# A change to a kernel

A Trainium2 kernel in raw Bass. Each change is traced through the code before it is run; then its result is given, and at the end why.

## The inputs

From the reference program:

~~~python
D_MODEL = 1024
BATCH = 1
SEQ = 256
DEPTH = 2
GLA_HEADS = 4
GLA_DK = 32
GLA_DV = 64
GLA_LOWRANK = 16
GLA_GATE_TAU = 16.0
MOBA_HEADS = 8
MOBA_HD = 64
MOBA_BLOCK = 256
MOBA_TOPK = 3
MOBA_QCHUNK = 128
ROT_DIM = MOBA_HD // 4
ROPE_THETA = 500000.0
HGRN_HEADS = 4
HGRN_DK = 64
HGRN_DV = 64
LIN_CHUNK = 16
GLA_KW = GLA_HEADS * GLA_DK
GLA_VW = GLA_HEADS * GLA_DV
MOBA_W = MOBA_HEADS * MOBA_HD
HGRN_KW = HGRN_HEADS * HGRN_DK
HGRN_VW = HGRN_HEADS * HGRN_DV
MIX_WIDTH = GLA_VW + MOBA_W + HGRN_VW
IN_SPLITS = (GLA_KW, GLA_KW, GLA_VW, GLA_VW, GLA_LOWRANK,
             MOBA_W, MOBA_W, MOBA_W,
             HGRN_KW, HGRN_KW, HGRN_VW, HGRN_VW)
IN_COLS = sum(IN_SPLITS)
MOE_GROUPS = 4
MOE_EXPERTS_PER_GROUP = 4
MOE_N_EXPERTS = MOE_GROUPS * MOE_EXPERTS_PER_GROUP
MOE_TOPK = 2
MOE_FF = 512
NORM_EPS = 1e-6
kernel_name = 'hymba_style_gla_moba_hgrn2_hmoe'
_drawn_inputs = setup_inputs
def setup_inputs(seed: int = 0) -> dict:
    key = jax.random.key(seed)
    ks = jax.random.split(key, 17)
    f32 = jnp.float32
    nrm = lambda k, shape, s: jax.random.normal(k, shape, f32) * s
    gain = lambda k, shape: 1.0 + 0.02 * jax.random.normal(k, shape, f32)
    return {
        'x': nrm(ks[0], (BATCH, SEQ, D_MODEL), 1.0),
        'attn_norm_g': gain(ks[1], (DEPTH, D_MODEL)),
        'w_in': nrm(ks[2], (DEPTH, D_MODEL, IN_COLS), D_MODEL ** -0.5),
        'gla_gk_w2': nrm(ks[3], (DEPTH, GLA_LOWRANK, GLA_KW), GLA_LOWRANK ** -0.5),
        'gla_gk_b': nrm(ks[4], (DEPTH, GLA_KW), 0.1),
        'gla_norm_g': gain(ks[5], (DEPTH, GLA_DV)),
        'moba_qnorm_g': gain(ks[6], (DEPTH, MOBA_HD)),
        'moba_knorm_g': gain(ks[7], (DEPTH, MOBA_HD)),
        'hgrn_lb_param': nrm(ks[8], (DEPTH, HGRN_KW), 1.0),
        'hgrn_norm_g': gain(ks[9], (DEPTH, HGRN_DV)),
        'w_out': nrm(ks[10], (DEPTH, MIX_WIDTH, D_MODEL), MIX_WIDTH ** -0.5),
        'ffn_norm_g': gain(ks[11], (DEPTH, D_MODEL)),
        'w_router_group': nrm(ks[12], (DEPTH, D_MODEL, MOE_GROUPS), D_MODEL ** -0.5),
        'w_router_expert': nrm(ks[13], (DEPTH, D_MODEL, MOE_N_EXPERTS), D_MODEL ** -0.5),
        'w_exp_gate': nrm(ks[14], (DEPTH, MOE_N_EXPERTS, D_MODEL, MOE_FF), D_MODEL ** -0.5),
        'w_exp_up': nrm(ks[15], (DEPTH, MOE_N_EXPERTS, D_MODEL, MOE_FF), D_MODEL ** -0.5),
        'w_exp_down': nrm(ks[16], (DEPTH, MOE_N_EXPERTS, MOE_FF, D_MODEL), MOE_FF ** -0.5),
    }
def setup_inputs(seed=0):
    import zlib
    import numpy as np
    out = dict(_drawn_inputs(seed))
    spreads = {}
    factors = {'moba_qnorm_g': 4.238, 'moba_knorm_g': 6.873}
    for name, (base, spread) in spreads.items():
        noise = np.random.default_rng([zlib.crc32(name.encode()), seed]).standard_normal(out[name].shape)
        drawn = base * np.exp(spread * noise) if base else spread * noise
        out[name] = __import__('jax').numpy.asarray(drawn.astype(out[name].dtype))
    for name, factor in factors.items():
        out[name] = (out[name] * factor).astype(out[name].dtype)
    return out
~~~

## The kernel

This version passes the check below. Parts that the changes do not touch are left out, as marked.

~~~python
from contextlib import ExitStack
import numpy as np
import concourse.bass as bass
from concourse import mybir
F32 = mybir.dt.float32
U32 = mybir.dt.uint32
I32 = mybir.dt.int32
ALU = mybir.AluOpType
ACT = mybir.ActivationFunctionType
AX = mybir.AxisListType
P = 128
D_MODEL = 1024
SEQ = 256
DEPTH = 2
NT = SEQ // P
KC = D_MODEL // P
LIN_HEADS = 8
# ... lines 18 to 20 left out
HEAD = 64
LIN_CHUNK = 16
MOBA_HEADS = 8
EXPERTS = 16
GROUPS = 4
FF = 512
FC = FF // P
EPS = 1e-6
GLA_TAU = 16.0
SLOTS = 64
ROUNDS = SEQ // SLOTS
PAIRS = EXPERTS // 2
# ... lines 33 to 36 left out
A_Q, A_K, A_V, A_G, A_LR, B_Q, B_K, B_V, C_Q, C_F, C_I, C_G = (
    0, 128, 256, 512, 768, 784, 1296, 1808, 2320, 2576, 2832, 3088)
IN_CHUNKS = [(C_Q, 512), (A_G, 272), (A_Q, 256), (B_Q, 512), (B_K, 512), (A_V, 256), (C_I, 512), (B_V, 512)]
LAST_UNIT = [1, 3, 4, 7, 9, 10, 12, 14]
# ... lines 41 to 46 stand in the diff
PG_ATT, PG_FFN, PG_ROUTER, P_GLA, P_QN, P_KN, P_HGRN, P_LB, P_GKB, P_W2 = 0, 8, 16, 24, 25, 26, 27, 28, 30, 31
NR = GROUPS + EXPERTS
P_WR = P_W2 + P
NPAR = P_WR + KC * NR
# ... lines 51 to 94 left out
    add("slot", np.tile(np.arange(SLOTS), (P, 1)))
# ... lines 96 to 113 left out
class Signal:
    def __init__(self, sem, per, ahead=0):
        self.sem, self.per, self.ahead = sem, per, ahead
    def by(self, ins, k=1):
        ins.then_inc(self.sem, k)
        return ins
    def at(self, base, n):
        return base * self.per + (n + self.ahead)
def build(nc, a, out):
    with ExitStack() as ctx:
        def sb(name, cols, dt=F32):
            return ctx.enter_context(nc.sbuf_tensor(name, [P, cols], dt))
        def view(t, off, *dims):
            n = int(np.prod(dims))
            v = t[:, off:off + n]
            if len(dims) == 2:
                v = v.rearrange("p (a b) -> p a b", a=dims[0])
            elif len(dims) == 3:
                v = v.rearrange("p (a b c) -> p a b c", a=dims[0], b=dims[1])
            return v
        ncst = sum(n for _, n in CONSTS.values())
        cst = sb("cst", ncst)
        par_all = sb("par_all", DEPTH * NPAR)
        ring = sb("ring", RING * RING_ELEMS)
# ... lines 138 to 151 stand in the diff
            return view(cst, off, *(dims or (n,)))
        ident, head_ones, all_ones, before, swap = (const(n) for n in ("ident", "head_ones", "all_ones", "before", "swap"))
        cos, sin, causal = const("cos"), const("sin"), const("causal")
        masks = const("masks", LEVELS, P)
        eps, one = const("eps"), const("one")
        x_tok = view(x_buf, 0, NT, D_MODEL)
        xn = view(n_buf, 0, NT, KC, P)
        mix_t = view(n_buf, 0, KC, SEQ)
        h_t = view(t_buf, 0, KC, SEQ)
        qf, kf, b_chunk, b_full = (view(lin_buf, i * 3 * SEQ, 3, SEQ) for i in range(4))
        gates = view(gate_buf, 0, 4, SEQ)
# ... lines 163 to 172 stand in the diff
        sq_qk = view(n_buf, 0, 2, 2 * SEQ)
        rs_qk = view(n_buf, 4 * SEQ, 2, 2 * SEQ)
        sq_lin = view(t_buf, 0, 2, 2 * SEQ)
        rs_lin = view(t_buf, 4 * SEQ, 2, 2 * SEQ)
# ... lines 177 to 181 left out
        xg = view(work, 0, KC, P)
        sel = view(work, 1024, NT, P)
        selw = view(work, 1280, NT, P)
        selw_t = view(work, 1536, SEQ)
        silu_g = view(work, 1792, FC, P)
        hid = view(work, 2304, FC, P)
# ... lines 188 to 194 stand in the diff
        lbt = small[:, 88:110]
        NCOL = 2 * PAIRS * ROUNDS + 4
        pos_r = view(small, 112, NT, NCOL)
        comb_r = view(small, 112 + NT * NCOL, NT, NCOL)
        def sem(name):
            return ctx.enter_context(nc.semaphore(name))
        def signal(name, per, ahead=0):
            return Signal(sem(name), per, ahead)
        s_ident, s_cst, s_par = sem("identity_in"), sem("constants_in"), sem("params_in")
        s_x = [sem(f"x_tile{t}_in") for t in range(NT)]
        s_prep = sem("params_prepared")
# ... lines 206 to 213 stand in the diff
        s_pj = signal("projected", 15)
# ... lines 215 to 224 left out
        s_st = signal("level_scores_taken", 4 * LEVELS)
# ... lines 226 to 232 stand in the diff
        s_lo = signal("linear_out", 2)
        s_lmix = signal("linear_mixed", 2)
# ... lines 235 to 238 left out
        s_mt = signal("moba_probs_transposed", 4)
        s_mtc = signal("moba_probs_t_copied", 4)
        s_mo = signal("moba_out", 4)
        s_moc = signal("moba_out_copied", 4)
        s_wo = signal("out_projected", OUT_CHUNKS)
# ... lines 244 to 251 stand in the diff
        s_lg = signal("router_logits", 1)
# ... lines 253 to 256 left out
        s_np = signal("pair_count", 1)
# ... lines 258 to 267 left out
        m_htc = signal("hidden_t_copied", 1)
# ... lines 269 to 280 stand in the diff
        xt_bank, lg_bank = (4, 6, 4, 6), (7, 5)
# ... lines 282 to 285 left out
        def _(sp):
            for t in range(NT):
                sp.dma_start(x_tok[:, t], a["x"][0, t * P:(t + 1) * P]).then_inc(s_x[t], 16)
            def chunk_used(l, j):
                if j < len(IN_CHUNKS):
# ... lines 291 to 337 stand in the diff
            sp.wait_ge(s_out, 16 * NT)
# ... lines 339 to 346 stand in the diff
            def transpose_tokens(l):
                for t in range(NT):
                    pe.wait_ge(s_xn.sem, s_xn.at(l, t + 1))
                    for half in range(2):
# ... lines 351 to 372 left out
            def level(l, n):
# ... lines 374 to 379 left out
                for hh in range(2):
                    for t in range(NT):
                        for i in range(4):
                            f, r0, r1 = head_rows(hh * 4 + i)
# ... lines 384 to 388 left out
            def cross(l):
# ... lines 390 to 392 left out
                for hh in range(2):
                    for i in range(4):
                        f, r0, r1 = head_rows(hh * 4 + i)
# ... lines 396 to 399 left out
            def weighted_values(bank, i, h, v0, scores):
                r0 = (h % 2) * HEAD
# ... lines 402 to 406 left out
            def square_sums(l, g):
# ... lines 408 to 414 left out
                elif g == 3:
                    pe.wait_ge(s_hs.sem, s_hs.at(l, 1))
# ... lines 417 to 420 left out
            def swap_halves(l, g):
# ... lines 422 to 425 left out
                elif g == 1:
                    pe.wait_ge(s_hs.sem, s_hs.at(l, 3))
# ... lines 428 to 432 left out
            def moba_scores(l, hp):
# ... lines 434 to 441 left out
                for i in range(2):
                    r0 = i * HEAD
                    q_, k_ = mq[r0:r0 + HEAD, hp, :], mk[r0:r0 + HEAD, hp, :]
                    bank = score_banks[hp].start + i
                    mm(banks[:, bank, 0:P], q_[:, 0:P], k_[:, 0:P], start=True, stop=True, tile_position=(r0, 0))
                    s_ms.by(mm(banks[:, bank, P:3 * P], q_[:, P:SEQ], k_[:, 0:SEQ], start=True, stop=True,
                               tile_position=(r0, 0)))
            def moba_transpose(l, hp):
# ... lines 450 to 452 left out
                elif hp == 2:
                    pe.wait_ge(s_hs.sem, s_hs.at(l, 6))
# ... lines 455 to 461 left out
            def moba_values(l, hp):
                pe.wait_ge(s_mtc.sem, s_mtc.at(l, hp + 1))
                if hp < 2:
                    pe.wait_ge(s_lmix.sem, s_lmix.at(l, hp + 1))
# ... lines 466 to 486 left out
            def router_logits(l, j):
                pe.wait_ge(s_xtc.sem, s_xtc.at(l, j + 1))
                wr = pcol(l, P_WR, KC * NR).rearrange("p (c n) -> p c n", n=NR)
                for c in (2 * j, 2 * j + 1):
                    for t in range(NT):
                        last = mm(banks[:, lg_bank[t], 0:NR], h_t[:, c, t * P:(t + 1) * P], wr[:, c, :],
                                  start=c == 0, stop=c == KC - 1)
# ... lines 494 to 500 stand in the diff
                units = [
# ... lines 502 to 517 left out
                ]
# ... lines 519 to 525 stand in the diff
                        pe.wait_ge(s_flow.sem, s_flow.at(l, 1))
                        pe.wait_ge(s_ev.sem, s_ev.at(l, 3))
                        pe.wait_ge(s_par, 16)
                    if u == 11:
                        pe.wait_ge(s_ev.sem, s_ev.at(l, 10))
                    if u == 12:
                        pe.wait_ge(s_hs.sem, s_hs.at(l, 2))
                    if u == 13:
                        pe.wait_ge(s_hs.sem, s_hs.at(l, 4))
                    if u == 14:
                        pe.wait_ge(s_mqk.sem, s_mqk.at(l, 2))
                    last = work_of(u)
                    s_pj.by(last)
# ... lines 539 to 562 left out
                project(13)
# ... lines 564 to 571 stand in the diff
                pe.wait_ge(s_st.sem, s_st.at(l, 4 * LEVELS))
# ... lines 573 to 583 left out
                moba_values(l, 0)
# ... lines 585 to 601 stand in the diff
                    if j >= 1:
# ... lines 603 to 611 left out
                mm(banks[:, 5, 0:16], before, chosen[:, 0], start=True, stop=True)
                mm(banks[:, 5, 16:32], all_ones, chosen[:, 0], start=True, stop=False)
# ... lines 614 to 623 stand in the diff
                    for t in range(NT):
# ... lines 625 to 652 stand in the diff
                    pe.wait_ge(m_h.sem, m_h.at(it, 1))
                    for c in range(FC):
                        last = nc.tensor.transpose(banks[:, 3, c * P:(c + 1) * P], hid[:, c, :], ident)
# ... lines 656 to 672 stand in the diff
                    for i in range(4):
                        t, nh = i // 2, i % 2
                        bank = (7, 2)[i % 2]
                        pe.wait_ge(m_yc.sem, m_yc.at(it, 2))
# ... lines 677 to 683 stand in the diff
            steps = [0]
            def link(ins):
# ... lines 686 to 692 stand in the diff
                    act.wait_ge(m_xadd.sem, m_xadd.at(base, 2 * t - 2))
                    s_ssq.by(fn(n_buf[:, t * D_MODEL:(t + 1) * D_MODEL], x_tok[:, t, :], ACT.Square, accum_out=ssq[:, t:t + 1]))
# ... lines 695 to 701 stand in the diff
            act.dma_start(par_all[:, :], a["params"]).then_inc(s_par, 16)
            act.dma_start(cst[:, EARLY:], a["consts"][:, EARLY:]).then_inc(s_cst, 16)
# ... lines 704 to 710 stand in the diff
                def copy_unit(u):
# ... lines 712 to 727 left out
                    elif u < 10:
                        dst, i = ((mq, 0), (mq, 2), (mk, 0), (mk, 2))[u - 6]
# ... lines 730 to 739 left out
                def level_decay(n):
                    act.wait_ge(s_dist.sem, s_dist.at(l, n))
                    link(fn(dist[n % 2], dist[n % 2], ACT.Abs))
                    s_fall.by(fn(fall[n % 2], dist[n % 2], ACT.Exp, scale=-1.0))
                def square_qk(g):
                    if g >= 2:
                        act.wait_ge(s_ss.sem, s_ss.at(l, g - 1))
# ... lines 747 to 758 stand in the diff
                link(fn(gk_e, gk_z, ACT.Abs))
                link(fn(gk_e, gk_e, ACT.Exp, scale=-1.0))
                s_gke.by(fn(gk_e, gk_e, ACT.Ln, bias=one))
# ... lines 762 to 768 left out
# ... lines 769 to 783 stand in the diff
                level_decay(8)
                for i in range(4):
                    act.wait_ge(s_sc.sem, s_sc.at(l, 4 * LEVELS + i + 1))
                    src = banks[:, 4 + i, 0:2 * P].rearrange("p (h i) -> p h i", h=2)
                    s_stx.by(fn(st_pair[:, :, i, P:2 * P], src, ACT.Copy))
                copy_unit(14)
                def moba_exp(hp):
                    act.wait_ge(s_mm.sem, s_mm.at(l, hp + 1))
                    for i in range(2):
                        bank = score_banks[hp].start + i
                        for qt in range(2):
                            c = 2 * i + qt
                            cols = slice(0, P) if qt == 0 else slice(P, 3 * P)
                            last = fn(prob[hp][:, i, cols], banks[:, bank, cols], ACT.Exp, bias=nb4[hp][:, c:c + 1],
                                      scale=HEAD ** -0.5, accum_out=sum4[hp][:, c:c + 1])
                    s_me.by(last)
                def copy_turned(hp):
                    act.wait_ge(s_mt.sem, s_mt.at(l, hp + 1))
                    if hp >= 2:
                        act.wait_ge(s_mo.sem, s_mo.at(l, hp - 1))
                    s_mtc.by(fn(prob_t[hp % 2], banks[:, turn_banks[hp], 0:3 * P], ACT.Copy))
                def copy_mixed(hp):
                    act.wait_ge(s_mo.sem, s_mo.at(l, hp + 1))
# ... lines 807 to 809 left out
                for g in range(2):
                    act.wait_ge(s_lo.sem, s_lo.at(l, g + 1))
# ... lines 812 to 819 stand in the diff
# ... lines 820 to 822 left out
                for j in range(OUT_CHUNKS):
                    for t in range(NT):
                        act.wait_ge(s_xa.sem, s_xa.at(l, NT * j + t + 1))
                        junk = work[:, (NT * j + t) * OUT_COLS:(NT * j + t + 1) * OUT_COLS]
                        s_pssq.by(fn(junk, x_tok[:, t, j * OUT_COLS:(j + 1) * OUT_COLS], ACT.Square,
                                     accum_out=ssq_part[:, t, j:j + 1]))
# ... lines 829 to 849 stand in the diff
                    m_htc.by(fn(hid_t, banks[:, 3, :].rearrange("p (c s) -> p c s", c=FC), ACT.Copy))
                    act.wait_ge(m_free.sem, m_free.at(it, RING))
                    for nh in range(2):
# ... lines 853 to 859 stand in the diff
            steps = [0]
            def link(ins):
                steps[0] += 1
                ins.then_inc(s_vec, 1)
                dve.wait_ge(s_vec, steps[0])
            def pc(c, n=1):
                return pcol(l, c, n)
            v.memset(small[:, 0:320], 0.0).then_inc(m_xadd.sem, m_xadd.ahead)
            v.memset(small[:, 320:640], 0.0).then_inc(m_free.sem, m_free.ahead)
            dve.wait_ge(m_xadd.sem, m_xadd.ahead)
            dve.wait_ge(m_free.sem, m_free.ahead)
            def prepare_params():
                lb_cols = [pcol(k, P_LB, 2) for k in range(DEPTH)]
                top, tot, part = lbt[:, 16:18], lbt[:, 18:20], lbt[:, 20:22]
# ... lines 874 to 897 left out
            base = 0
            for l in range(DEPTH):
# ... lines 900 to 907 stand in the diff
                for t in range(NT):
                    for half in range(2):
                        b = 2 * t + half
# ... lines 911 to 947 left out
                def take_scores(n):
                    mask = masks[:, n:n + 1, :].unsqueeze(1)
                    for i in range(4):
                        dve.wait_ge(s_sc.sem, s_sc.at(l, 4 * n + i + 1))
                        src = banks[:, 4 + i, :].rearrange("p (h t i) -> p h t i", h=2, t=NT)
                        dst = st_pair[:, :, i, :].rearrange("p h (k c) -> p h k c", k=3)[:, :, 0:3:2, :]
                        if n == 0:
                            s_st.by(v.tensor_tensor(dst, src, bc(mask, 2, NT, P), ALU.mult))
                        else:
                            dve.wait_ge(s_st.sem, s_st.at(l, 4 * (n - 1) + i + 1))
# ... lines 958 to 964 stand in the diff
# ... lines 965 to 995 left out
                def moba_max(hp):
                    dve.wait_ge(s_ms.sem, s_ms.at(l, 2 * hp + 2))
                    first = banks[:, score_banks[hp], 0:P]
# ... lines 999 to 1006 left out
                def moba_normalise(hp):
# ... lines 1008 to 1010 left out
                    v.tensor_tensor(prob[hp][:, :, 0:P], prob[hp][:, :, 0:P], bc(r[:, :, 0:1], 2, P), ALU.mult)
                    s_mp.by(v.tensor_tensor(prob[hp][:, :, P:3 * P], prob[hp][:, :, P:3 * P], bc(r[:, :, 1:2], 2, 2 * P), ALU.mult))
# ... lines 1013 to 1019 stand in the diff
                    dve.wait_ge(s_lmix.sem, s_lmix.at(l, g + 1))
# ... lines 1021 to 1034 left out
                        s_xa.by(v.tensor_tensor(xs, xs, banks[:, wo_bank[j], t * OUT_COLS:(t + 1) * OUT_COLS], ALU.add))
# ... lines 1036 to 1043 stand in the diff
                lg, le = logits[:, :, 0:GROUPS], logits[:, :, GROUPS:NR]
# ... lines 1045 to 1089 left out
                for r in range(ROUNDS):
                    link(v.tensor_scalar(pos_r[:, :, r * NE:(r + 1) * NE], slots_, -1.0 - r * SLOTS, None, ALU.add))
                    link(v.tensor_copy(comb_r[:, :, r * NE:(r + 1) * NE], comb))
                fullest, over = rt[:, 420:421], rt[:, 424:424 + ROUNDS - 1]
# ... lines 1094 to 1102 stand in the diff
                            pos = pos_r[:, t, bass.ds(c + e, 1)]
                            wgt = comb_r[:, t, bass.ds(c + e, 1)]
                            o = slice(e * SLOTS, (e + 1) * SLOTS)
                            v.tensor_scalar(sel[:, t, o], const("slot"), pos, None, ALU.is_equal)
                            last = v.tensor_scalar(selw[:, t, o], const("slot"), pos, wgt, ALU.is_equal, ALU.mult)
                    m_sel.by(last)
                def copy_gathered(half, value):
                    dve.wait_ge(m_g.sem, value)
                    g = pc(PG_FFN + 4 * half, 4).unsqueeze(2)
                    m_xg.by(v.tensor_tensor(xg[:, 4 * half:4 * half + 4, :], banks[:, half, :].rearrange("p (c s) -> p c s", c=4),
                                            bc(g, 4, P), ALU.mult))
# ... lines 1114 to 1123 stand in the diff
                    for half in range(2):
                        copy_gathered(half, m_g.at(it + l, 2 + half + 1))
                    for i in range(4):
                        t, nh = i // 2, i % 2
                        dve.wait_ge(m_z.sem, m_z.at(it, i + 1))
# ... lines 1129 to 1135 stand in the diff
    from concourse import mybir as _mybir
# ... lines 1137 to 1152 left out
~~~

## The check

Each version is built for the chip and then run in the instruction-level simulator with its race detector on. The run must end, and the outputs must be finite and agree with the reference within bounds. A version can fail by a data race, a semaphore race, a deadlock, NaN or inf, wrong values, a read of memory that it has not written, or a refusal by the build. The simulator fills memory that was never written with NaN and refuses most reads of bytes that still belong to an earlier tile. The race detector takes semaphore waits and drains, with what follows from them, as order. Queue order serves between TensorE's matmuls and transposes, except in the row-tile case below; on another engine it does not order a compute instruction's write after an earlier compute instruction's read, whatever the distance. It also counts as data races, when nothing orders them, two engines on one PSUM bank and 32-partition quadrant, reads included; two matmuls from different row tiles of one tiling mode into one bank and quadrant; and two Pool instructions in which different Q7 cores both read or both write the same 16 partitions, the cores being counted from each operand's start partition. A wait on an engine's compute instruction covers its earlier compute instructions. Most reads of SBUF or PSUM bytes last written under another tensor's name are refused, padding included.

## Change 1, to the kernel above

~~~diff
--- before.py
+++ after.py
@@ -41,6 +41,8 @@
 OUT_COLS = 256
 OUT_CHUNKS = D_MODEL // OUT_COLS
 RING = 6
+EXPERT_CHUNKS = [("w_exp_gate", 0), ("w_exp_gate", 1), ("w_exp_up", 1), ("w_exp_up", 0), ("w_exp_down", 0), ("w_exp_down", 1)]
+EXTRA = 3
 RING_ELEMS = 4096
 ATT_CHUNKS = len(IN_CHUNKS) + OUT_CHUNKS
 assert ATT_CHUNKS % RING == 0
@@ -138,14 +140,13 @@
         x_buf = sb("x_buf", NT * D_MODEL)
         n_buf = sb("n_buf", NT * D_MODEL)
         t_buf = sb("t_buf", KC * SEQ)
-        lin_buf = sb("lin_buf", 4 * 3 * SEQ)
-        gate_buf = sb("gate_buf", 4 * SEQ)
-        v_buf = sb("v_buf", NT * D_MODEL)
-        mqk_buf = sb("mqk_buf", 2 * 4 * SEQ)
-        work = sb("work", 8 * 3 * SEQ)
-        st_buf = sb("st_buf", LIN_HEADS * 3 * P)
+        att_buf = sb("att_buf", EXTRA * RING_ELEMS)
+        lin_buf, gate_buf = view(att_buf, 0, 12 * SEQ), view(att_buf, 12 * SEQ, 4 * SEQ)
+        st_buf, dist_buf = view(att_buf, 16 * SEQ, LIN_HEADS * 3 * P), view(att_buf, 28 * SEQ, 4 * SEQ)
+        v_buf, mqk_buf = view(att_buf, 32 * SEQ, NT * D_MODEL), view(att_buf, 40 * SEQ, 8 * SEQ)
+        work = sb("work", 7 * 3 * SEQ)
         small = sb("small", 640)
-        npairs_i = sb("npairs_i", 2, I32)
+        nturns_i = sb("nturns_i", DEPTH, I32)
         banks = ctx.enter_context(nc.psum_tensor("banks", [P, 8, 512], F32))
         def const(name, *dims):
             off, n = CONSTS[name]
@@ -163,10 +164,10 @@
         v_tok = view(v_buf, 0, NT, D_MODEL)
         mq, mk = view(mqk_buf, 0, 4, SEQ), view(mqk_buf, 4 * SEQ, 4, SEQ)
         w3 = 3 * SEQ
-        dist = [view(work, (4 * i + 0) * w3, w3) for i in range(2)]
-        fall = [view(work, (4 * i + 1) * w3, w3) for i in range(2)]
-        q_lvl = [view(work, (4 * i + 2) * w3, 3, SEQ) for i in range(2)]
-        k_lvl = [view(work, (4 * i + 3) * w3, 3, SEQ) for i in range(2)]
+        dist = [view(work, 0, w3), view(dist_buf, 0, w3)]
+        fall = [view(work, (1 + 3 * i) * w3, w3) for i in range(2)]
+        q_lvl = [view(work, (2 + 3 * i) * w3, 3, SEQ) for i in range(2)]
+        k_lvl = [view(work, (3 + 3 * i) * w3, 3, SEQ) for i in range(2)]
         log_d = view(work, 0, 3, SEQ)
         st = view(st_buf, 0, LIN_HEADS, 3 * P)
         st_pair = st_buf[:, :].rearrange("p (h i c) -> p h i c", h=2, i=4)
@@ -188,7 +189,7 @@
         hid_t = view(work, 2816, FC, P)
         y_e = view(work, 3328, D_MODEL)
         rt = view(work, 4352, 1024)
-        ssq, std, rstd = small[:, 0:2], small[:, 2:4], small[:, 4:6]
+        ssq, rstd = small[:, 0:2], small[:, 4:6]
         ssq_part = view(small, 8, NT, OUT_CHUNKS)
         mx4, nb4, sum4, rsum4 = ([small[:, 16 + 16 * k + 4 * i:20 + 16 * k + 4 * i] for i in range(4)] for k in range(4))
         lb_one_all, lb_ind_all = view(small, 80, DEPTH, 2), view(small, 84, DEPTH, 2)
@@ -206,8 +207,9 @@
         s_lb, s_lbe = sem("lower_bounds"), sem("lower_bound_exp")
         s_out = sem("out_stored")
         s_slot = [sem(f"slot{i}_in") for i in range(RING)]
+        s_extra = [sem(f"extra{i}_in") for i in range(EXTRA)]
         s_ssq = signal("square_sums", NT)
-        s_std = signal("std", NT)
+        s_rs = signal("token_rstd", NT)
         s_xn = signal("tokens_normed", NT)
         s_tr = signal("tokens_transposed", 2 * NT)
         s_ht = signal("h_t_ready", 2 * NT)
@@ -226,7 +228,7 @@
         s_stx = signal("cross_scores_taken", 4)
         s_sq = signal("head_squares", 6)
         s_ss = signal("head_square_sums", 6)
-        s_hs = signal("head_std", 6)
+        s_hs = signal("head_rstd", 6)
         s_nrm = signal("moba_normed", 4)
         s_rot = signal("moba_swapped", 4)
         s_mqk = signal("moba_qk_ready", 4)
@@ -244,8 +246,7 @@
         s_xa = signal("x_attended", 2 * OUT_CHUNKS)
         s_pssq = signal("part_square_sums", NT * OUT_CHUNKS)
         s_rssq = signal("router_square_sums", 1)
-        s_rstd = signal("router_std", 1)
-        s_rinv = signal("router_rstd", 1)
+        s_rstd = signal("router_rstd", 1)
         s_xe = signal("expert_tokens_normed", 1)
         s_xt = signal("x_transposed", OUT_CHUNKS)
         s_xtc = signal("x_t_copied", OUT_CHUNKS)
@@ -269,12 +270,17 @@
         m_yc = signal("down_copied", 2)
         m_z = signal("scattered", 4)
         m_xadd = signal("x_added", 4, ahead=4)
-        m_free = signal("expert_chunks_used", RING, ahead=RING)
+        m_free = signal("expert_chunks_used", RING, ahead=2 * RING)
         def pcol(l, c, n=1, rows=P):
             return par_all[0:rows, l * NPAR + c:l * NPAR + c + n]
         pair_banks = {"A": slice(0, 2), "B": slice(2, 4), "C": slice(6, 8)}
         score_banks = [pair_banks[k] for k in "ABCB"]
         turn_banks = [pair_banks[k] for k in "AACA"]
+        def slot_in(engine, l, j, loads, half, base):
+            engine.wait_ge(s_slot[j], 16 * ((half if j < EXTRA else base) + 2 * l + loads))
+        def expert_chunk(k, j, n):
+            buf = att_buf if k == 1 and j < EXTRA else ring
+            return buf[:, j * RING_ELEMS:(j + 1) * RING_ELEMS].rearrange("p (e c n) -> p e c n", e=2, n=n)
         wo_bank = (2, 3, 0, 1)
         unit_bank = (0, 1, 2, 3, 0, 1, 2, 3, 0, 1, 2, 1, 0, 3, 2)
         ss_bank, rot_bank = (3, 0, 2, 3, 6, 7), (1, 2, 0, 1)
@@ -291,47 +297,66 @@
                     sp.wait_ge(s_pj.sem, s_pj.at(l, LAST_UNIT[j] + 1))
                 else:
                     sp.wait_ge(s_wo.sem, s_wo.at(l, j - len(IN_CHUNKS) + 1))
-            base = 0
+            base, half = 0, 0
             for l in range(DEPTH):
-                for j in range(ATT_CHUNKS):
+                def load_attention(j):
                     if j >= RING:
                         chunk_used(l, j - RING)
                     elif l > 0:
-                        sp.wait_ge(m_free.sem, m_free.at(base, j + 1 - RING))
-                    slot = ring[:, (j % RING) * RING_ELEMS:(j % RING + 1) * RING_ELEMS]
+                        sp.wait_ge(m_free.sem, m_free.at(base, j + 1 - (2 * RING if j < EXTRA else RING)))
                     if j < len(IN_CHUNKS):
                         c0, n = IN_CHUNKS[j]
-                        dst = slot[:, 0:KC * n].rearrange("p (c n) -> p c n", c=KC)
                         src = a["w_in"][l].rearrange("(p c) n -> p c n", c=KC)[:, :, c0:c0 + n]
                     else:
                         c0, n = (j - len(IN_CHUNKS)) * OUT_COLS, OUT_COLS
-                        dst = slot[:, 0:KC * n].rearrange("p (c n) -> p c n", c=KC)
                         src = a["w_out"][l].rearrange("(c p) n -> p c n", c=KC)[:, :, c0:c0 + n]
+                    s = (j % RING) * RING_ELEMS
+                    dst = ring[:, s:s + KC * n].rearrange("p (c n) -> p c n", c=KC)
                     sp.dma_start(dst, src).then_inc(s_slot[j % RING], 16)
-                def load_pair(before, first=False):
-                    for j in range(RING):
-                        kind, half = j // 2, j % 2
-                        if first:
-                            chunk_used(l, ATT_CHUNKS - RING + j)
-                        else:
-                            sp.wait_ge(m_free.sem, m_free.at(base + before, j + 1))
-                        e0 = ((before + 1) % PAIRS) * 2
-                        name = ("w_exp_gate", "w_exp_up", "w_exp_down")[kind]
-                        w = a[name][l][bass.ds(e0, 2)]
-                        rows = KC if kind < 2 else FC
-                        run = rows * (FF if kind < 2 else D_MODEL) // 2
-                        src = w.rearrange("e (p c) n -> p e (c n)", p=P)[:, :, half * run:(half + 1) * run]
-                        dst = ring[:, j * RING_ELEMS:(j + 1) * RING_ELEMS].rearrange("p (e r) -> p e r", e=2)
-                        sp.dma_start(dst, src).then_inc(s_slot[j], 16)
-                load_pair(-1, first=True)
-                with sp.Fori(0, PAIRS - 1) as p:
-                    load_pair(p)
+                def load_expert(pair, k, j):
+                    name, hf = EXPERT_CHUNKS[j]
+                    w = a[name][l][bass.ds((pair % PAIRS) * 2, 2)]
+                    run = RING_ELEMS // 2
+                    src = w.rearrange("e (p c) n -> p e (c n)", p=P)[:, :, hf * run:(hf + 1) * run]
+                    dst = expert_chunk(k, j, run)[:, :, 0]
+                    done = s_extra[j] if k == 1 and j < EXTRA else s_slot[j]
+                    sp.dma_start(dst, src).then_inc(done, 16)
+                for j in range(ATT_CHUNKS):
+                    load_attention(j)
+                for j in range(2):
+                    chunk_used(l, ATT_CHUNKS - RING + j)
+                    load_expert(0, 0, j)
+                sp.wait_ge(s_lo.sem, s_lo.at(l, 2))
+                sp.wait_ge(s_lmix.sem, s_lmix.at(l, 2))
+                load_expert(1, 1, 1)
+                sp.wait_ge(s_mt.sem, s_mt.at(l, 4))
+                load_expert(1, 1, 0)
+                sp.wait_ge(s_mo.sem, s_mo.at(l, 4))
+                load_expert(1, 1, 2)
+                for j in range(2, RING):
+                    chunk_used(l, ATT_CHUNKS - RING + j)
+                    load_expert(0, 0, j)
+                def load_turn(q):
+                    for k in (1, 2):
+                        pair = 2 * q + k
+                        for j in range(EXTRA, RING):
+                            sp.wait_ge(m_free.sem, m_free.at(base + pair, j + 1 - RING))
+                            load_expert(pair, k % 2, j)
+                        for j in range(EXTRA):
+                            sp.wait_ge(m_free.sem, m_free.at(base + pair, j + 1 - RING))
+                            load_expert(pair + 1, (k + 1) % 2, j)
+                with sp.Fori(0, PAIRS // 2 - 1) as q:
+                    load_turn(q)
                 sp.wait_ge(s_np.sem, s_np.at(l, 1))
-                n = sp.value_load(npairs_i[0:1, l:l + 1], min_val=PAIRS, max_val=PAIRS * ROUNDS)
-                with sp.If(n > PAIRS):
-                    with sp.Fori(PAIRS - 1, n - 1) as p:
-                        load_pair(p)
-                base = base + n
+                turns = sp.value_load(nturns_i[0:1, l:l + 1], min_val=PAIRS // 2, max_val=PAIRS // 2 * ROUNDS)
+                with sp.If(turns > PAIRS // 2):
+                    with sp.Fori(PAIRS // 2 - 1, turns - 1) as q:
+                        load_turn(q)
+                half = half + turns
+                base = half * 2
+                for j in range(EXTRA, RING):
+                    sp.wait_ge(m_free.sem, m_free.at(base, j + 1 - 2 * RING))
+                    load_expert(PAIRS - 1, 1, j)
             for t in range(NT):
                 sp.wait_ge(m_xadd.sem, m_xadd.at(base, 2 * t - 2))
                 sp.dma_start(out[0, t * P:(t + 1) * P], x_tok[:, t]).then_inc(s_out, 16)
@@ -339,8 +364,8 @@
         @block.tensor
         def _(pe):
             mm = nc.tensor.matmul
-            def chunk_in(l, j, base):
-                pe.wait_ge(s_slot[j % RING], 16 * (2 * l + base + j // RING + 1))
+            def chunk_in(l, j):
+                slot_in(pe, l, j % RING, j // RING + 1, half, base)
             def ring_slot(j, n):
                 s = j % RING
                 return ring[:, s * RING_ELEMS:s * RING_ELEMS + KC * n].rearrange("p (c n) -> p c n", c=KC)
@@ -494,7 +519,7 @@
                 return last
             lin_c, moba_c = (0, 1, 6, 7), (2, 3, 4, 5)
             pe.wait_ge(s_ident, 16)
-            base = 0
+            base, half = 0, 0
             for l in range(DEPTH):
                 transpose_tokens(l)
                 pe.wait_ge(s_ht.sem, s_ht.at(l, 4))
@@ -519,7 +544,7 @@
                 def project(u):
                     j, work_of = units[u]
                     if j is not None and (u == 0 or units[u - 1][0] != j):
-                        chunk_in(l, j, base)
+                        chunk_in(l, j)
                     if 4 <= u < 11:
                         pe.wait_ge(s_ev.sem, s_ev.at(l, u - 3))
                     if u == 5:
@@ -564,8 +589,8 @@
                 swap_halves(l, 2)
                 level(l, 7)
                 swap_halves(l, 3)
+                project(14)
                 cross(l)
-                project(14)
                 for hp in range(3):
                     moba_scores(l, hp)
                 pe.wait_ge(s_stx.sem, s_stx.at(l, 4))
@@ -585,17 +610,17 @@
                 moba_transpose(l, 2)
                 moba_values(l, 1)
                 moba_transpose(l, 3)
-                chunk_in(l, len(IN_CHUNKS), base)
+                chunk_in(l, len(IN_CHUNKS))
                 pe.wait_ge(s_me.sem, s_me.at(l, 4))
                 project_out(0, 0, lin_c)
                 moba_values(l, 2)
-                chunk_in(l, len(IN_CHUNKS) + 1, base)
+                chunk_in(l, len(IN_CHUNKS) + 1)
                 project_out(1, 0, lin_c)
                 moba_values(l, 3)
                 pe.wait_ge(s_moc.sem, s_moc.at(l, 4))
                 for j in range(OUT_CHUNKS):
                     if j >= 2:
-                        chunk_in(l, len(IN_CHUNKS) + j, base)
+                        chunk_in(l, len(IN_CHUNKS) + j)
                     for t in range(NT):
                         last = project_out(j, t, moba_c if j < 2 and t == 0 else lin_c + moba_c)
                     s_wo.by(last)
@@ -614,10 +639,10 @@
                 mm(banks[:, 5, 16:32], before, chosen[:, 1], start=False, stop=True)
                 mm(banks[:, 5, 32:48], all_ones, chosen[:, 0], start=True, stop=False)
                 s_pos.by(mm(banks[:, 5, 32:48], all_ones, chosen[:, 1], start=False, stop=True))
-                def gather(half):
-                    for c in range(4 * half, 4 * half + 4):
+                def gather(hf):
+                    for c in range(4 * hf, 4 * hf + 4):
                         for t in range(NT):
-                            last = mm(banks[:, half, (c % 4) * P:(c % 4 + 1) * P], xn[:, t, c, :], sel[:, t, :],
+                            last = mm(banks[:, hf, (c % 4) * P:(c % 4 + 1) * P], xn[:, t, c, :], sel[:, t, :],
                                       start=t == 0, stop=t == NT - 1)
                     m_g.by(last)
                 def turn_selection():
@@ -625,28 +650,34 @@
                         last = nc.tensor.transpose(banks[:, 4, t * P:(t + 1) * P], selw[:, t, :], ident)
                     m_swt.by(last)
                 pe.wait_ge(s_np.sem, s_np.at(l, 1))
-                n_pairs = pe.value_load(npairs_i[0:1, l:l + 1], min_val=PAIRS, max_val=PAIRS * ROUNDS)
+                turns = pe.value_load(nturns_i[0:1, l:l + 1], min_val=PAIRS // 2, max_val=PAIRS // 2 * ROUNDS)
                 pe.wait_ge(m_sel.sem, m_sel.at(base, l + 1))
                 pe.wait_ge(s_xe.sem, s_xe.at(l, 1))
                 gather(0)
                 gather(1)
                 turn_selection()
-                with pe.Fori(0, n_pairs) as p:
-                    it = base + p
+                def expert_pair(q, k):
+                    it = base + 2 * q + k
+                    def expert_chunk_in(j):
+                        if j >= EXTRA:
+                            slot_in(pe, l + 1, j, q * 2 + k + 1, half, base)
+                        elif k == 0:
+                            slot_in(pe, l + 1, j, q + 1, half, base)
+                        else:
+                            pe.wait_ge(s_extra[j], 16 * (half + q + 1))
                     pe.wait_ge(m_xg.sem, m_xg.at(it + l, 2))
                     for kind, bank in ((0, 3), (1, 4)):
                         if kind == 1:
                             pe.wait_ge(m_swc.sem, m_swc.at(it + l, 1))
-                        for half in range(2):
-                            j = 2 * kind + half
-                            pe.wait_ge(s_slot[j], 16 * (2 * (l + 1) + 1 + it))
-                            w = ring[:, j * RING_ELEMS:(j + 1) * RING_ELEMS].rearrange("p (e c n) -> p e c n", e=2, n=FF)
+                        for j in (2 * kind, 2 * kind + 1):
+                            expert_chunk_in(j)
+                            w = expert_chunk(k, j, FF)
                             for c in range(4):
                                 for e in range(2):
                                     r0 = e * SLOTS
-                                    k = half * 4 + c
-                                    last = mm(banks[r0:r0 + SLOTS, bank, :], xg[:, k, r0:r0 + SLOTS], w[:, e, c, :],
-                                              start=k == 0, stop=k == KC - 1, tile_position=(0, r0), skip_group_check=True)
+                                    row = EXPERT_CHUNKS[j][1] * 4 + c
+                                    last = mm(banks[r0:r0 + SLOTS, bank, :], xg[:, row, r0:r0 + SLOTS], w[:, e, c, :],
+                                              start=j % 2 == 0 and c == 0, stop=j % 2 == 1 and c == 3, tile_position=(0, r0), skip_group_check=True)
                             m_free.by(last)
                     pe.wait_ge(m_sel.sem, m_sel.at(it + l, 2))
                     gather(0)
@@ -656,17 +687,16 @@
                     m_ht.by(last)
                     turn_selection()
                     pe.wait_ge(m_htc.sem, m_htc.at(it, 1))
-                    for half in range(2):
-                        j = 4 + half
-                        pe.wait_ge(s_slot[j], 16 * (2 * (l + 1) + 1 + it))
-                        w = ring[:, j * RING_ELEMS:(j + 1) * RING_ELEMS].rearrange("p (e c n) -> p e c n", e=2, n=D_MODEL)
+                    for j in (4, 5):
+                        expert_chunk_in(j)
+                        w = expert_chunk(k, j, D_MODEL)
                         for c in range(2):
                             for nh in range(2):
                                 for e in range(2):
                                     r0 = e * SLOTS
-                                    k = half * 2 + c
-                                    last = mm(banks[r0:r0 + SLOTS, 5 + nh, :], hid_t[:, k, r0:r0 + SLOTS],
-                                              w[:, e, c, nh * 512:(nh + 1) * 512], start=k == 0, stop=k == FC - 1,
+                                    row = EXPERT_CHUNKS[j][1] * 2 + c
+                                    last = mm(banks[r0:r0 + SLOTS, 5 + nh, :], hid_t[:, row, r0:r0 + SLOTS],
+                                              w[:, e, c, nh * 512:(nh + 1) * 512], start=row == 0, stop=row == FC - 1,
                                               tile_position=(0, r0), skip_group_check=True)
                         m_free.by(last)
                     gather(1)
@@ -677,7 +707,11 @@
                         pe.wait_ge(m_xadd.sem, m_xadd.at(it, i - 1))
                         m_z.by(mm(banks[:, bank, :], selw_t[:, t * P:(t + 1) * P], y_e[:, nh * 512:(nh + 1) * 512],
                                   start=True, stop=True))
-                base = base + n_pairs
+                with pe.Fori(0, turns) as q:
+                    for k in range(2):
+                        expert_pair(q, k)
+                half = half + turns
+                base = half * 2
         @block.scalar
         def _(act):
             fn = nc.scalar.activation
@@ -686,7 +720,10 @@
                 steps[0] += 1
                 ins.then_inc(s_act, 1)
                 act.wait_ge(s_act, steps[0])
-            def token_std(l, base):
+            def inverse_root(done, dst, sums, n):
+                link(fn(dst, sums, ACT.Ln, bias=eps, scale=1.0 / n))
+                done.by(fn(dst, dst, ACT.Exp, scale=-0.5))
+            def token_rstd(l, base):
                 for t in range(NT):
                     if l == 0:
                         act.wait_ge(s_x[t], 16)
@@ -695,7 +732,7 @@
                     act.wait_ge(s_ssq.sem, s_ssq.at(l, t + 1))
                     if l == 0 and t == 0:
                         act.wait_ge(s_par, 16)
-                    s_std.by(fn(std[:, t:t + 1], ssq[:, t:t + 1], ACT.Sqrt, bias=eps, scale=1.0 / D_MODEL))
+                    inverse_root(s_rs, rstd[:, t:t + 1], ssq[:, t:t + 1], D_MODEL)
             def bank2(b):
                 return banks[:, b, :].rearrange("p (a b) -> p a b", a=2)
             act.dma_start(cst[:, 0:EARLY], a["consts"][:, 0:EARLY]).then_inc(s_ident, 16)
@@ -704,7 +741,7 @@
             act.wait_ge(s_ident, 16)
             base = 0
             for l in range(DEPTH):
-                token_std(l, base)
+                token_rstd(l, base)
                 if l == 0:
                     act.wait_ge(s_lb, 1)
                     fn(lbt[:, 0:2 * DEPTH], lbt[:, 0:2 * DEPTH], ACT.Exp).then_inc(s_lbe, 1)
@@ -747,12 +784,12 @@
                     act.wait_ge(s_ev.sem, s_ev.at(l, 7 + g))
                     src = (mq, mk)[g // 2][:, (g % 2) * 2:(g % 2) * 2 + 2, :].rearrange("p a b -> p (a b)")
                     s_sq.by(fn(sq_qk[:, g % 2], src, ACT.Square))
-                def head_std(g):
+                def head_rstd(g):
                     act.wait_ge(s_ss.sem, s_ss.at(l, g + 1))
                     if g in (2, 3):
                         act.wait_ge(s_nrm.sem, s_nrm.at(l, g - 1))
                     dst = (rs_qk if g < 4 else rs_lin)[:, g % 2]
-                    s_hs.by(fn(dst, banks[:, ss_bank[g], :], ACT.Sqrt, bias=eps, scale=1.0 / HEAD))
+                    inverse_root(s_hs, dst, banks[:, ss_bank[g], :], HEAD)
                 for u in range(6):
                     copy_unit(u)
                 act.wait_ge(s_ev.sem, s_ev.at(l, 6))
@@ -769,15 +806,15 @@
                 square_qk(1)
                 level_decay(4)
                 copy_unit(10)
-                head_std(0)
+                head_rstd(0)
                 level_decay(5)
                 square_qk(2)
-                head_std(1)
+                head_rstd(1)
                 square_qk(3)
                 copy_unit(11)
-                head_std(2)
+                head_rstd(2)
                 level_decay(6)
-                head_std(3)
+                head_rstd(3)
                 copy_unit(12)
                 level_decay(7)
                 copy_unit(13)
@@ -812,8 +849,8 @@
                     s_sq.by(fn(sq_lin[:, g], banks[:, 4 + g, :], ACT.Square))
                 copy_turned(0)
                 moba_exp(3)
-                head_std(4)
-                head_std(5)
+                head_rstd(4)
+                head_rstd(5)
                 copy_turned(1)
                 for hp in range(2, 4):
                     copy_mixed(hp - 2)
@@ -829,21 +866,20 @@
                     act.wait_ge(s_xt.sem, s_xt.at(l, j + 1))
                     s_xtc.by(fn(h_t[:, 2 * j:2 * j + 2, :], banks[:, xt_bank[j], :].rearrange("p (c t) -> p c t", c=2), ACT.Copy))
                 act.wait_ge(s_rssq.sem, s_rssq.at(l, 1))
-                s_rstd.by(fn(std, ssq, ACT.Sqrt, bias=eps, scale=1.0 / D_MODEL))
-                act.wait_ge(s_rinv.sem, s_rinv.at(l, 1))
+                inverse_root(s_rstd, rstd, ssq, D_MODEL)
+                act.wait_ge(s_rstd.sem, s_rstd.at(l, 1))
                 for t in range(NT):
                     last = fn(xn[:, t], x_tok[:, t].rearrange("p (q c) -> p c q", c=KC), ACT.Copy, scale=rstd[:, t:t + 1])
                 s_xe.by(last)
                 act.wait_ge(s_ra.sem, s_ra.at(l, 1))
                 s_re.by(fn(rt[:, R_EXP:R_EXP + 10], rt[:, R_EXP:R_EXP + 10], ACT.Exp))
                 act.wait_ge(s_np.sem, s_np.at(l, 1))
-                n_pairs = act.value_load(npairs_i[0:1, l:l + 1], min_val=PAIRS, max_val=PAIRS * ROUNDS)
+                turns = act.value_load(nturns_i[0:1, l:l + 1], min_val=PAIRS // 2, max_val=PAIRS // 2 * ROUNDS)
                 def copy_selection(i):
                     act.wait_ge(m_swt.sem, i)
                     m_swc.by(fn(selw_t, banks[:, 4, 0:SEQ], ACT.Copy))
                 copy_selection(m_swt.at(base + l, 1))
-                with act.Fori(0, n_pairs) as p:
-                    it = base + p
+                def expert_pair(it):
                     act.wait_ge(m_free.sem, m_free.at(it, 2))
                     m_silu.by(fn(silu_g, banks[:, 3, :].rearrange("s (p c) -> s c p", c=FC), ACT.Silu))
                     act.wait_ge(m_ht.sem, m_ht.at(it, 1))
@@ -853,7 +889,10 @@
                         m_yc.by(fn(y_e[:, nh * 512:(nh + 1) * 512], banks[:, 5 + nh, :], ACT.Copy))
                     act.wait_ge(m_z.sem, m_z.at(it, 4))
                     copy_selection(m_swt.at(it + l, 2))
-                base = base + n_pairs
+                with act.Fori(0, turns) as q:
+                    for k in range(2):
+                        expert_pair(base + 2 * q + k)
+                base = base + turns * 2
         @block.vector
         def _(dve):
             v = nc.vector
@@ -900,8 +939,7 @@
                 lb, lb_one, lb_ind = pc(P_LB, 2), lb_one_all[:, l], lb_ind_all[:, l]
                 for t in range(NT):
                     r = rstd[:, t:t + 1]
-                    dve.wait_ge(s_std.sem, s_std.at(l, t + 1))
-                    link(v.reciprocal(r, std[:, t:t + 1]))
+                    dve.wait_ge(s_rs.sem, s_rs.at(l, t + 1))
                     s_xn.by(v.tensor_scalar(xn[:, t], x_tok[:, t].rearrange("p (q c) -> p c q", c=KC), r, None, ALU.mult))
                 if l == 0:
                     dve.wait_ge(s_par, 16)
@@ -958,7 +996,6 @@
                             s_st.by(v.copy_predicated(dst, bc(mask.bitcast(U32), 2, NT, P), src))
                 def moba_norm(g):
                     dve.wait_ge(s_hs.sem, s_hs.at(l, g + 1))
-                    link(v.reciprocal(rs_qk[:, g % 2], rs_qk[:, g % 2]))
                     m = (mq, mk)[g // 2][:, (g % 2) * 2:(g % 2) * 2 + 2, :].rearrange("p a b -> p (a b)")
                     s_nrm.by(v.scalar_tensor_tensor(m, m, pc(P_QN + g // 2), rs_qk[:, g % 2], ALU.mult, ALU.mult))
                 def moba_rotate(g):
@@ -1013,7 +1050,6 @@
                 def linear_mix(g):
                     tmp = dist[1][:, 0:2 * SEQ]
                     dve.wait_ge(s_hs.sem, s_hs.at(l, 5 + g))
-                    link(v.reciprocal(rs_lin[:, g], rs_lin[:, g]))
                     link(v.scalar_tensor_tensor(tmp, banks[:, 4 + g, :], pc((P_GLA, P_HGRN)[g]), rs_lin[:, g], ALU.mult, ALU.mult))
                     dst = mix_t[:, 6 * g:6 * g + 2, :]
                     s_lmix.by(v.tensor_tensor(dst, tmp.rearrange("p (a b) -> p a b", a=2), gates[:, 2 * g:2 * g + 2, :], ALU.mult))
@@ -1036,8 +1072,6 @@
                 dve.wait_ge(s_pssq.sem, s_pssq.at(l, NT * OUT_CHUNKS))
                 s_rssq.by(v.tensor_reduce(ssq.unsqueeze(2), ssq_part, AX.X, ALU.add))
                 dve.wait_ge(s_rstd.sem, s_rstd.at(l, 1))
-                s_rinv.by(v.reciprocal(rstd, std))
-                dve.wait_ge(s_rinv.sem, s_rinv.at(l, 1))
                 NE = EXPERTS
                 chosen = view(rt, 0, NT, NE)
                 logits = view(rt, 32, NT, NR)
@@ -1094,9 +1128,9 @@
                 link(v.tensor_reduce(fullest, banks[:, 5, 32:48], AX.X, ALU.max))
                 link(v.tensor_scalar(over, const("edges"), fullest, None, ALU.is_lt))
                 link(v.tensor_reduce(fullest, over, AX.X, ALU.add))
-                s_np.by(v.tensor_scalar(npairs_i[:, l:l + 1], fullest, float(PAIRS), float(PAIRS), ALU.mult, ALU.add))
+                s_np.by(v.tensor_scalar(nturns_i[:, l:l + 1], fullest, float(PAIRS // 2), float(PAIRS // 2), ALU.mult, ALU.add))
                 dve.wait_ge(s_np.sem, s_np.at(l, 1))
-                n_pairs = dve.value_load(npairs_i[0:1, l:l + 1], min_val=PAIRS, max_val=PAIRS * ROUNDS)
+                turns = dve.value_load(nturns_i[0:1, l:l + 1], min_val=PAIRS // 2, max_val=PAIRS // 2 * ROUNDS)
                 def select(c):
                     for t in range(NT):
                         for e in range(2):
@@ -1114,10 +1148,10 @@
                 select(0)
                 for half in range(2):
                     copy_gathered(half, m_g.at(base + l, half + 1))
-                with dve.Fori(0, n_pairs) as p:
-                    it = base + p
+                def expert_pair(q, k):
+                    it = base + 2 * q + k
                     dve.wait_ge(m_free.sem, m_free.at(it, 1))
-                    select(2 * p + 2)
+                    select(4 * q + 2 * k + 2)
                     dve.wait_ge(m_silu.sem, m_silu.at(it, 1))
                     dve.wait_ge(m_free.sem, m_free.at(it, 4))
                     m_h.by(v.tensor_tensor(hid, silu_g, banks[:, 4, :].rearrange("s (p c) -> s c p", c=FC), ALU.mult))
@@ -1129,7 +1163,10 @@
                         dve.wait_ge(m_xadd.sem, m_xadd.at(it, i - 3))
                         xs = x_tok[:, t, nh * 512:(nh + 1) * 512]
                         m_xadd.by(v.tensor_tensor(xs, xs, banks[:, (7, 2)[i % 2], :], ALU.add))
-                base = base + n_pairs
+                with dve.Fori(0, turns) as q:
+                    for k in range(2):
+                        expert_pair(q, k)
+                base = base + turns * 2
 def kernel(**inputs):
     import numpy as _np
     import concourse.bacc as _bacc
~~~

### Trace

1. The diff, hunk by hunk.
 - Constants: `EXPERT_CHUNKS` (gate 0, gate 1, up 1, up 0, down 0, down 1) and `EXTRA = 3`.
 - Buffers: `att_buf` of 12288 columns replaces `lin_buf`, `gate_buf`, `v_buf`, `mqk_buf` and `st_buf`, which become views; `work` goes from 6144 to 5376 columns; `nturns_i` replaces `npairs_i`.
 - `dist[1]` moves to `dist_buf`; `fall`, `q_lvl`, `k_lvl` move inside `work`.
 - Semaphores: `s_extra` added; `s_std`, `s_rinv` dropped; `m_free` ahead is 12.
 - SP loads: pairs alternate between ring and `att_buf` for j < 3, with a turn of two pairs.
 - PE: new chunk waits, unrolled pair loop, up-chunk order, `project(14)` before `cross`.
 - ACT: Sqrt becomes Ln then Exp; DVE loses its reciprocals.

2. Views of views. `view(t, off, ...)` slices `t[:, off:off+n]`; `lin_buf` is now such a slice, and `qf` slices it again with 2-D indexing. `st_buf[:, :].rearrange(...)` also acts on a slice. With one dim, `view` returns the plain slice, so all are 2-D.
 Extents: 12*256=3072, gate 3072..4096, st 4096..7168 (8*3*128=3072), dist 7168..8192, v 8192..10240, mqk 10240..12288. Total is 12288 = 3*4096. The views are disjoint.
 `dist[1]` has 768 of 1024 columns, and `linear_mix` uses 512 of them. All share one tensor name, `att_buf`, so expert weights arrive under that name too.

3. `work`: dist0 is 0..768, fall0 768, q0 1536, k0 2304..3072, fall1 (1+3)*768=3072, q1 3840, k1 4608..5376. It ends exactly at 5376. `rt` at 4352+1024 also ends at 5376, and `junk` is 8*256=2048. In bounds. Space: old columns 3072+1024+2048+2048+6144+3072=17408; new 12288+5376=17664. Growth is 256 columns, 1 KiB per partition. The full total cannot be formed, since `CONSTS` is left out.

4. Is a dead `att_buf` chunk overwritten too early? Chunk 1 (4096..8192, st and dist) is loaded after `s_lo` 2 and `s_lmix` 2. `s_lo` covers the linear output matmuls reading `st`; `s_lmix` covers both final readers of `tmp`, which is `dist[1]`. The DVE's second `link` precedes the counted write. The other level work on `dist[1]` precedes those.
 Chunk 0 (lin, gate) follows that plus `s_mt` 4. Gates were read by `linear_mix`; lin data by the level 0 matmuls and DVE's level work, before the linear out on PE.
 Chunk 2 (v, mqk) waits `s_mo` 4: the last value matmul of moba, with scores earlier on the same PE queue. `mq`, `mk` are read by DVE and ACT only before scores. These three close.

5. Could SP blocking there starve PE? Ring chunks 2..5 for pair 0 (`out_projected` waits) are loaded after `s_mo`; `load_attention` for all 12 comes earlier. Slots 0 and 1 (attention chunks 6 and 7) free at `s_pj` of units 12 and 14, already reached by then. Slots 2..5 carry attention chunks 8..11, waiting on `s_wo` 1..4. Nothing in attention needs expert chunks, so no cycle.

6. Slot counts. Per layer the ring gets two attention loads per slot. For j<3 the ring gets pair 0 in front, then in each turn k=1: pair+1=2q+2, kind (k+1)%2=0 ring. k=2: pair 2q+3, kind 1, extra. So a layer with T turns loads ring[j<3]: 1+(T-1)=T, and extra: T. `half` sums T. `slot_in` for attention waits 16*(half+2l+loads). At l=0: 1, 2. Correct. For experts l+1: half+2l+2+q+1: q=0 gives 3. Correct. Extra: 16*(half+q+1). Correct.
 For j>=3: pair 0 up front; each turn k=1 loads pair 2q+1, k=2 loads 2q+2; after the loop pair `PAIRS-1` (7). Total 1+2(T-1)+1=2T = base step. PE waits base+2(l+1)+2q+k+1. Correct.
 Kinds: `load_expert` for j>=3 always uses ring. Pair identity: after T=4 turns, the last is pair 7; with T=8, last is 15 mod 8=7. Correct. Ring loads at q: (2q+k)%8 with q a loop register, as the old `(before+1) % PAIRS` did.

7. `m_free`, per 6 and ahead 12, so `at(b,n)=6b+n+12`. PE increments per pair: `m_free.by(last)` sits, by indentation, at the level of the `for kind` body. In the diff, in the gate/up section it is printed with the same indent as `for c in range(4):`, i.e. inside `for j`. The printed gate loop: `for j in (2 * kind, ...):` is at 24 columns, `for c` at 28, and `m_free.by(last)` at 28. So per chunk. Down: `for j` at 20, `m_free` at 24, per chunk. Six per pair.
 Initial increment: `m_free.ahead`=12 via one memset.
 After pair it chunk j is used, the value is 12+6*it+j+1, equal to `at(it, j+1)`. In load_turn, pair=2q+k waits `at(base+pair, j+1-6)` = `at(base+pair-1, j+1)`: use by pair-1. For j>=3 that is the previous user of the ring slot. For j<3 it loads pair+1 into the buffer used by pair-1: same kind. Correct.
 Final: `at(base, j+1-12)` with the new base= `at(base-2, j+1)`: use by the second last pair. The ring slot's previous user is pair base-2 (loads per slot consecutive, last being base-1). Correct.
 Next layer attention: j<3 waits `at(base, j+1-12)`, use by base-2, the last ring pair (even). j>=3 waits use by base-1. Correct.

8. Does SP deadlock in its loop? q=0,k=1: j=3..5 wait for pair 0's uses of 3..5; PE pair 0 has chunks 0..5 loaded. Then j=0..2 wait pair 0 uses, done. k=2: waits pair 1 use of 3..5, loaded just now; pair 1's 0..2 are in `att_buf`. It flows. The last turn: pair 2T-2's chunks 0..5 are in (j>=3 at k=2 of q=T-2), pair 2T-1's extra loaded there, its j>=3 after the loop.
 However, the If between: SP waits `s_np` after the first PAIRS//2-1=3 turns, already reached by PE starting pairs.

9. Layer 2's `att_buf` writers: do they wait for layer 1's last extra use? DVE, ACT writers follow the layer's token norm, which waits `m_xadd` at base; that comes after PE's last pair, whose weights matmuls precede `m_z`. The new transposes also follow. For ACT, `m_xadd` at(base, 2t-2) means all four of the last pair for t=1. DVE itself performs x_add after waiting `m_z`. Closed.

10. Accumulation. Gate: row 0..7 over j 0,1, start at j=0,c=0. Up: j=2 is half 1, j=3 half 0; start when j%2==0 and c==0, stop at j=3,c=3. Sum order only. Down: start row==0, j=4 has half 0. Down chunk: source half is 2 rows × 1024 = 2048 per expert, `run`=2048. `expert_chunk(k, j, run)[:, :, 0]`: rearrange e=2, n=2048, c=1; index gives [P,2,2048]. Source matches.

11. Ln/Exp: `rstd = exp(-0.5*ln(x/n+eps))`, equal to the inverse root. `done` counts only the Exp; `link` orders Ln before Exp. In `inverse_root(s_rstd, rstd, ssq)`: who read `rstd` earlier? DVE's token norm, long before, ordered through `s_xn` and everything after. `rstd[:, t]` for layer 1: last read by ACT's xn copies and DVE router; ordered via `m_xadd`, whose DVE increments follow.
 `head_rstd` intermediate write to `dst`: g=2,3 wait `s_nrm`. `sq`/`rs` g 4,5 go to `t_buf`. PE writes of the bank precede.
 ACT then waits `s_rstd` before its xn reads; DVE's later read of `rstd` waits `s_rstd` too. `small` std columns 2:4 unused. `bias=eps` on Ln: same const column as Sqrt's.

12. PSUM after removing DVE's reciprocals: banks unaffected. `project(14)` before `cross`: unit 14 uses bank `unit_bank[14]`=2, waits `s_mqk` 2. Cross writes banks 4..7 per `s_stx` copy. Does something cycle? ACT runs `level_decay(8)`, cross copies on `s_sc`, then `copy_unit(14)`; cross comes after project(14) on PE and needs no copy 14 in printed lines. `project(14)` needs `s_mqk` 2 from DVE, whose rotation depends on `swap_halves`, already issued. DVE's order between the level-8 products and rotation is in left-out lines; rotation 2 uses swaps 0..1, earlier on PE, so it needs nothing from unit 14. Bank 2 prior: rot_bank g=2 is 0, g=1 is 2, read by mqk 2, waited. Closed.

13. `work` aliasing. Formerly dist1 sat in `work`; now level scratch lies at new offsets. `log_d` is `work[0:768]`, the same as `dist[0]`, as before. What lies in the left-out lines 177 to 181 (`prob`, `prob_t`, gk scratch)? `prob` overlays were made against offsets in `work` or elsewhere; 4*768=3072 columns for prob plus 2*384 for prob_t is 3840, which fits 5376, yet the definitions are hidden.
 With `dist[1]` formerly at 3072..3840, `linear_mix` reading `tmp` there had to avoid whatever of these overlays lies in `work`; the move out separates it from those. The remaining question is new: fall1 3072, q1 3840, k1 4608 against probs written after levels. Level 8 uses index 0 (even): 0..3072, unchanged in offset except dist0/fall0/q0/k0, which were 0,768,1536,2304 before: identical. Level 7 uses index 1 at 3072..5376, formerly 3072..6144, so the union is a subset. Level 7 readers on PE come before level 8 and `moba_scores`, and `prob` writes wait on `s_mm`, which follows those scores. Closed as far as printed.

14. Turn counts: `over` sums to 0..3; times 4 plus 4 gives 4..16 turns, thus 8..32 pairs. `NCOL`=2*8*4+4=68; select(4q+2k+2) at q=15,k=1 starts at 64, within 68. Name `half` in DVE's for loops is its own; in PE, `half` is now an outer counter. `transpose_tokens` has `for half in range(2)` inside a nested function, so local. `gather(hf)` renamed. `expert_pair` and `expert_chunk_in` read closures `half`, `base`, rebinding only after use. `load_turn` likewise before `half` changes.

15. Weighing. Counts, buffers and waits agree on every printed path. The riskiest new access is the DMA into `att_buf` during attention, closed by `s_lo`, `s_lmix`, `s_mt` and `s_mo`. Residual risk lies in left-out readers and the space total. The forecast is that it passes.

Verdict before the run: it passes the check (chance of passing: 77 in 100).

### Result

The version passed the check.

## Why change 1 passed

A near version was refused by the build:

~~~text
negative_wait: it waits on a semaphore against a negative constant, or a register that may be negative, for which a chip waits for ever: leave such a wait out: ['SP_tmp_311', 'SP_tmp_315', 'SP_tmp_321', 'SP_tmp_325', 'SP_tmp_329', 'SP_tmp_618', 'SP_tmp_622']
~~~

From that version to this one (the hunks that bear on the fault; 6 others are left out):

~~~diff
--- before.py
+++ after.py
@@ -270,5 +271,5 @@
         m_z = signal("scattered", 4)
         m_xadd = signal("x_added", 4, ahead=4)
-        m_free = signal("expert_chunks_used", RING, ahead=RING)
+        m_free = signal("expert_chunks_used", RING, ahead=2 * RING)
         def pcol(l, c, n=1, rows=P):
             return par_all[0:rows, l * NPAR + c:l * NPAR + c + n]
~~~

The most fragile place is SP's look-back of two pairs: `m_free.at(base, j + 1 - 2 * RING)` at the layer's end, and `j + 1 - (2 * RING if j < EXTRA else RING)` in `load_attention`. `at` gives 6*base + n + ahead. With `ahead=2 * RING` these constants become 6*base + j + 1: at least 1 for j 0..2 and 4, 5, 6 for j 3..5. The starting `then_inc(m_free.sem, m_free.ahead)` supplies the same 12, so each wait keeps its meaning.

The near version had `ahead=RING`, which leaves 6*base + j - 5. That is -5, -4, -3 for the three attention loads of the second layer, and -2, -1, 0 for the final loads in each layer. The negative ones number 2 + 3 + 2 = 7, as many as the ids in the message. Matching `SP_tmp_311`, `SP_tmp_315` to the first layer's end, the next three to attention and `SP_tmp_618`, `SP_tmp_622` to the second end is likely, since the message prints no expressions.

The rule comes from the message: a wait on a register that may be negative is refused. With `min_val=PAIRS // 2`, base is at least 8 there, so the near version's smallest real value would be 43 (not run); likely the build did not use that bound.

On a chip. No chip run of this version is shown, and a pass in the simulator leaves that open.

The trace in hindsight. Step 7 decided it: "`at(b,n)=6b+n+12`" with "Initial increment: `m_free.ahead`=12" shows each look-back names the right use. It did not test the sign of the wait value, which is why 12 is needed.

Three false statements. Step 4: "The DVE's second `link`"; `linear_mix` keeps one `link`, its reciprocal's being removed. Step 7: "at the level of the `for kind` body"; that body is at 24 columns and `m_free.by(last)` at 28, inside `for j`, as the same step then finds. Step 13: "2*384 for prob_t is 3840"; `copy_turned` fills each of two `prob_t` buffers from `banks[:, turn_banks[hp], 0:3 * P]`, where `turn_banks[hp]` is a slice of two banks, so each has 768 columns and the sum is 3072 + 1536 = 4608, which is still below 5376.

Steps 4, 12 and 13 rested partly on left-out readers, DVE order and `prob` layout; step 3 left the space total open. The pass settles these for the check.

To carry over. When a wait looks back further than its semaphore's head start, add up the constant left beside the loop or base register: here the build refused those left negative, so the head start and its initial increment must grow together.
